# A change to a kernel

A Trainium2 kernel in raw Bass. Each change is traced through the code before it is run; then its result is given, and at the end why.

## The inputs

From the reference program:

~~~python
D_MODEL = 1024
BATCH = 1
SEQ = 256
DEPTH = 1
HEAD_DIM = 64
N_Q_HEADS = D_MODEL // HEAD_DIM
N_KV_HEADS = N_Q_HEADS // 4
Q_PER_KV = N_Q_HEADS // N_KV_HEADS
ATTN_WIDTH = N_Q_HEADS * HEAD_DIM
KV_WIDTH = N_KV_HEADS * HEAD_DIM
WINDOW = 128
ATTN_BLOCK = 128
ROPE_THETA = 10000.0
CONV_WIDTH = D_MODEL
CONV_KERNEL = 3
N_BRANCH = 2
IN_WIDTH = ATTN_WIDTH + 2 * KV_WIDTH + 3 * CONV_WIDTH + N_BRANCH * D_MODEL
N_EXPERTS = 32
TOP_K = 4
D_FF = D_MODEL
SWIGLU_LIMIT = 7.0
SWIGLU_ALPHA = 1.702
MOE_BLOCK = 128
RMS_EPS = 1e-5
kernel_name = "hybrid_swa_shortconv_moe_block"
_drawn_inputs = setup_inputs
def setup_inputs(seed: int = 0) -> dict:
    key = jax.random.key(seed)
    ks = jax.random.split(key, 20)
    f32 = jnp.float32
    nrm = lambda k, shape, s: jax.random.normal(k, shape, f32) * s
    L = DEPTH
    return {
        "x": nrm(ks[0], (BATCH, SEQ, D_MODEL), 1.0),
        "g_mix": 1.0 + nrm(ks[1], (L, D_MODEL), 0.02),
        "w_in": nrm(ks[2], (L, D_MODEL, IN_WIDTH), D_MODEL ** -0.5),
        "b_in": nrm(ks[3], (L, IN_WIDTH), 0.02),
        "sinks": nrm(ks[4], (L, N_Q_HEADS), 0.5),
        "w_conv": nrm(ks[5], (L, CONV_KERNEL, CONV_WIDTH), CONV_KERNEL ** -0.5),
        "w_attn_o": nrm(ks[6], (L, ATTN_WIDTH, D_MODEL), ATTN_WIDTH ** -0.5),
        "w_conv_o": nrm(ks[7], (L, CONV_WIDTH, D_MODEL), CONV_WIDTH ** -0.5),
        "w_out": nrm(ks[8], (L, D_MODEL, D_MODEL), D_MODEL ** -0.5),
        "g_ffn": 1.0 + nrm(ks[9], (L, D_MODEL), 0.02),
        "w_router": nrm(ks[10], (L, D_MODEL, N_EXPERTS), D_MODEL ** -0.5),
        "b_router": nrm(ks[11], (L, N_EXPERTS), 0.01),
        "w_gate": nrm(ks[12], (L, N_EXPERTS, D_MODEL, D_FF), D_MODEL ** -0.5),
        "b_gate": nrm(ks[13], (L, N_EXPERTS, D_FF), 0.02),
        "w_up": nrm(ks[14], (L, N_EXPERTS, D_MODEL, D_FF), D_MODEL ** -0.5),
        "b_up": nrm(ks[15], (L, N_EXPERTS, D_FF), 0.02),
        "w_down": nrm(ks[16], (L, N_EXPERTS, D_FF, D_MODEL), D_FF ** -0.5),
        "b_down": nrm(ks[17], (L, N_EXPERTS, D_MODEL), 0.02),
        "g_final": 1.0 + nrm(ks[18], (D_MODEL,), 0.02),
    }
def setup_inputs(seed=0):
    import zlib
    import numpy as np
    out = dict(_drawn_inputs(seed))
    spreads = {}
    factors = {'sinks': 4.911, 'b_gate': 6.776, 'b_up': 8.0, 'b_down': 6.53, 'g_final': 2.902}
    for name, (base, spread) in spreads.items():
        noise = np.random.default_rng([zlib.crc32(name.encode()), seed]).standard_normal(out[name].shape)
        drawn = base * np.exp(spread * noise) if base else spread * noise
        out[name] = __import__('jax').numpy.asarray(drawn.astype(out[name].dtype))
    for name, factor in factors.items():
        out[name] = (out[name] * factor).astype(out[name].dtype)
    return out
~~~

## The kernel

This version passes the check below. Parts that the changes do not touch are left out, as marked.

~~~python
from contextlib import ExitStack
import concourse.bass as bass
import numpy as np
from concourse import mybir
F32 = mybir.dt.float32
F32R = mybir.dt.float32r
BF16 = mybir.dt.bfloat16
I32 = mybir.dt.int32
U32 = mybir.dt.uint32
ALU = mybir.AluOpType
ACT = mybir.ActivationFunctionType
AX = mybir.AxisListType
P = 128
D = 1024
KB = D // P
T = 256
TT = T // P
HD = 64
NQ = D // HD
NKV = NQ // 4
NE = 32
TOPK = 4
EPS = 1e-5
LIMIT, ALPHA = 7.0, 1.702
CW = 64
CAP = 64
NJ = T * TOPK // CAP - 1
NK = T // CAP - 1
NEVER = 999.0
MASKED = -3.0e38
PW = 256
BQ = D // 4
NIN = 6 * NKV + 2
NP1 = NIN + 12
RING1 = 3
RUN = 4
RUNS = KB // RUN
RING = 36 // RUN
AREAS = RUN // 2
PHYS = [5, 2, 3, 4, 1, 0, 6, 7, 8]
EARLY = 4
EP = 3 * RUNS
UNROLL = 3
MID = NE // UNROLL // 2
HALVED = (EP - 1, RING, NE * EP - 3, NE * EP - 1)
SSQ0 = 2 + 2 * NKV
RSTD0 = 3
WARM, KEEP_WARM = 4, 2
assert EP * UNROLL % RING == 0 and NE % UNROLL == 2
C_ID, C_COL, C_FIRST = 0, 128, 136
C_TRI, C_ONE, C_M0, C_M1 = 136, 264, 392, 520
C_IOTA = 776
C_COS, C_SIN = 840, 1096
C_UP = 1352
C_SEL = 1416
C_W = 1448
def shape_constants():
    c = np.zeros((P, C_W), np.float32)
    p = np.arange(P)
    c[:, C_ID:C_ID + P] = np.eye(P)
    c[:, C_TRI:C_TRI + P] = p[:, None] < p[None, :]
    c[:, C_ONE:C_ONE + P] = 1.0
    c[:, C_M0:C_M0 + P] = np.where(p[None, :] <= p[:, None], 0.0, MASKED)
    dist = p[:, None] + P - np.arange(2 * P)[None, :]
    c[:, C_M1:C_M1 + 2 * P] = np.where((dist >= 0) & (dist < P), 0.0, MASKED)
    c[:, C_IOTA:C_IOTA + CW] = np.where(np.arange(CW) < CAP, np.arange(CW) - NEVER, -5 * T - NEVER)
    half = HD // 2
# ... lines 68 to 77 left out
    def __init__(self, eng, sem):
        self.eng, self.sem, self.n, self.base = eng, sem, 0, 0
    def link(self, ins):
        ins.then_inc(self.sem, 1)
        self.n += 1
        self.eng.wait_ge(self.sem, self.base + self.n)
    def begin_loop(self, i, per_turn):
        self.at, self.per_turn, self.before = self.n, per_turn, self.base
        self.base = self.before + i * per_turn
    def end_loop(self, turns):
        assert self.n - self.at == self.per_turn, (self.n - self.at, self.per_turn)
        self.base = self.before
        self.n = self.at + self.per_turn * turns
def hybrid_block(nc, A, out):
    ctx = ExitStack()
    with ctx:
        def sb(name, shape, dt=F32):
            return ctx.enter_context(nc.sbuf_tensor(name, shape, dt))
        def sem(name):
            return ctx.enter_context(nc.semaphore(name))
# ... lines 98 to 116 left out
        G = sb("G", [P, TT, CW], BF16)
        tri16 = sb("tri16", [P, 2 * P], BF16)
        pos = sb("pos", [P, TT, NE + 1])
        wgt = sb("wgt", [P, TT, NE + 1])
        Mf = sb("Mf", [P, TT, NE])
        Mb = sb("Mb", [P, TT, NE], BF16)
        cnt = sb("cnt", [P, NE])
        novt = sb("novt", [P, 1], I32)
        psum = ctx.enter_context(nc.psum_tensor("psum", [P, 8, 512], F32))
        def slot(s):
            return ring[:, s // AREAS, (s % AREAS) * KB * PW:(s % AREAS + 1) * KB * PW]
        def parts(name, at, shape):
            return nc.alloc_sbuf_tensor_at(name, shape, F32R, offset=at)
        def at_slot(s):
            return ring_at + s * KB * PW * 4
        normed_at, mt_at = at_slot(16), at_slot(17)
        normed = nc.alloc_sbuf_tensor_at("normed", [P, TT, D], F32, offset=normed_at)
        mt = nc.alloc_sbuf_tensor_at("mt", [P, KB, T], F32, offset=mt_at)
        hH, hL = parts("hH", at_slot(4), [P, KB, T]), parts("hL", at_slot(5), [P, KB, T])
        zH, zL = parts("zH", at_slot(6), [P, KB, T]), parts("zL", at_slot(7), [P, KB, T])
        aH, aL = parts("aH", at_slot(8), [P, KB, T]), parts("aL", at_slot(9), [P, KB, T])
        w2 = parts("w2", at_slot(12), [P, 2, 2, 2, KB, P])
        wH, wL = w2[:, :, 0], w2[:, :, 1]
        mH, mL = parts("mH", mt_at, [P, KB, T]), parts("mL", normed_at, [P, KB, T])
        ga = mt
        gc = normed.rearrange("p t (k c) -> p (t k) c", c=T)
        kz = slot(3).rearrange("p (g h t) -> p g h t", g=NKV, h=2)
        h2k = h2b.rearrange("p a t (k i) -> p a (t k) i", k=KB)
        kd = kz.rearrange("p g h t -> p (g h) t")
        kcur = kd[:, 2 * NKV - 1, :]
        ph1 = nc.alloc_sbuf_tensor_at("ph1", [P, 3072], F32, offset=ph1_at)
        kT = ph1[:, 0:512].rearrange("p (b t) -> p b t", b=2)
        V = ph1[:, 512:1024].rearrange("p (a c) -> p a c", a=TT)
        vcur = ph1[:, 1024:1152].rearrange("p (a c) -> p a c", a=TT)
        q = ph1[:, 1152:1664].rearrange("p (b t) -> p b t", b=2)
        sm = work[:, 0:1536]
        pT = work[:, 1536:3072].rearrange("p (n q) -> p n q", q=P)
        raw = work[:, 3072:3584].rearrange("p (b t) -> p b t", b=2)
        swp = work[:, 3584:4096].rearrange("p (b t) -> p b t", b=2)
# ... lines 156 to 161 left out
        S = work[:, 256:512]
# ... lines 163 to 193 left out
        ident, tri, ones = cst[:, C_ID:C_ID + P], cst[:, C_TRI:C_TRI + P], cst[:, C_ONE:C_ONE + P]
        iota = cst[:, C_IOTA:C_IOTA + CW]
        count_up = cst[:, C_UP:C_UP + CW]
        g1T, bT, wcT, g2T = parT[:, 0:8], parT[:, 8:60], parT[:, 60:84], parT[:, 84:92]
        piece_full = [sem(f"piece_full{s}") for s in range(RING1)]
        slot_full = [sem(f"slot_full{s}") for s in range(RING)]
        weights_used = sem("weights_used")
        half_full, half_used = [sem(f"half_full{p}") for p in HALVED], sem("half_used")
        x_in = [sem(f"x_in{t}") for t in range(TT)]
        par_in, cst_in, rest_in, small_in = sem("par_in"), sem("cst_in"), sem("rest_in"), sem("small_in")
        seed_ready = sem("seed_ready")
        picked, pick_ready = sem("picked"), sem("pick_ready")
        bias_in, bias_cut, bias_rest, bias_out = sem("bias_in"), sem("bias_cut"), sem("bias_rest"), sem("bias_out")
        dve_step, act_step, pool_step = sem("dve_step"), sem("act_step"), sem("pool_step")
        ssq_ready, ms_ready, rstd_ready, normed_ready = (sem("ssq_ready"), sem("ms_ready"), sem("rstd_ready"),
                                                         sem("normed_ready"))
        par_turned, par_ready, x_turned, hT_ready = sem("par_turned"), sem("par_ready"), sem("x_turned"), sem("hT_ready")
        blocks_done = sem("blocks_done")
        wH_ready, first_high = sem("wH_ready"), sem("first_high")
        wL0_ready, wL1_ready = sem("wL0_ready"), sem("wL1_ready")
        hH_ready, zH_ready, zL_ready, aH_ready = sem("hH_ready"), sem("zH_ready"), sem("zL_ready"), sem("aH_ready")
        msum_ready, mH_ready = sem("msum_ready"), sem("mH_ready")
        raw_ready, kz_ready, kcur_ready = sem("raw_ready"), sem("kz_ready"), sem("kcur_ready")
        rotated = sem("rotated")
        bank6_read = sem("bank6_read")
        cc_ready, u_ready, vcur_ready = sem("cc_ready"), sem("u_ready"), sem("vcur_ready")
        z_ready, gates_ready = sem("z_ready"), sem("gates_ready")
        scores_ready, max_ready, p_ready, exp_ready = (sem("scores_ready"), sem("max_ready"), sem("p_ready"),
                                                       sem("exp_ready"))
        pT_turned, pT_ready, o_ready = sem("pT_turned"), sem("pT_ready"), sem("o_ready")
        branch_read, merged_ready, x1_ready = sem("branch_read"), sem("merged_ready"), sem("x1_ready")
        x1_turned, xT_ready, logits_ready = sem("x1_turned"), sem("xT_ready"), sem("logits_ready")
        xg_ready, high_ready, rest_ready, mid_ready, low_ready = (sem("xg_ready"), sem("high_ready"), sem("rest_ready"),
                                                                  sem("mid_ready"), sem("low_ready"))
        Gr_ready, slot_r_done, slot_r_ready = sem("Gr_ready"), sem("slot_r_done"), sem("slot_r_ready")
        shifted_ready, topexp_ready, M_ready, ranks_ready = (sem("shifted_ready"), sem("topexp_ready"),
                                                             sem("M_ready"), sem("ranks_ready"))
# ... lines 231 to 241 left out
        def pieces(w):
            return w.rearrange("(k p) n -> p k n", p=P)
# ... lines 244 to 246 left out
        KCOL, VCOL = D // PW, D // PW + 1
        first = (D + 512) // PW
        CB, CC, CX, GA, GC = (first + 4 * n for n in range(5))
        body_cols = [0, CC, CX, CB, GA, GC]
        def phys(r):
            return PHYS[r]
        block = ctx.enter_context(nc.Block())
        @block.sync
        def _(sp):
            def load1(s, src):
                sp.dma_start(slot(s).rearrange("p (k n) -> p k n", k=KB), src).then_inc(piece_full[s], 16)
            for t in range(TT):
                sp.dma_start(xres[:, t, :], A["x"][0, t * P:(t + 1) * P, :]).then_inc(x_in[t], 16)
# ... lines 260 to 267 left out
            def load_run(e, p, r):
                s = phys(p % RING)
                src = experts[r // RUNS][bass.ds(e, 1), :, r % RUNS, :, :]
                sp.dma_start(ring[:, s, :], src.rearrange("a p r n -> p (a r n)")).then_inc(slot_full[s], 16)
            def load_halves(e, p, r, wait):
                s = phys(p % RING)
                src = experts[r // RUNS][e:e + 1, :, r % RUNS, :, :]
                for h, at in enumerate((slice(0, RUN // 2), slice(RUN // 2, RUN))):
                    wait(h)
                    sp.dma_start(ring[:, s, h * RUN * D // 2:(h + 1) * RUN * D // 2],
                                 src[:, :, at, :].rearrange("a p r n -> p (a r n)"),
                                 ).then_inc((half_full[HALVED.index(p)], slot_full[s])[h], 16)
            def slot_split(n):
                sp.wait_ge(wL0_ready, n + (1 - RING1))
                sp.wait_ge(wL1_ready, n + (1 - RING1))
            ahead = [(0, 1), (0, 2), (0, 3), (0, 4), (0, 5), (1, 0)]
            with sp.Fori(0, NKV - 1) as i:
# ... lines 285 to 287 left out
            def place_bias(part):
                if part < 2:
                    sp.wait_ge(bias_cut, part + 1)
                else:
                    sp.wait_ge(bias_rest, 2)
                for quarter in range(4):
                    sp.dma_start(bias3[(2 - part) * NE:(3 - part) * NE, :, quarter * BQ:(quarter + 1) * BQ],
                                 bcut[quarter:P:4, part, :, :]).then_inc(bias_out, 16)
# ... lines 296 to 299 left out
            for nth, src in enumerate(tail):
                if n == NP1 - 2:
                    sp.wait_ge(blocks_done, 2 * (NIN + 2 * NKV - 1))
                    load_run(0, 2, 2)
                if n == NP1 - 1:
                    sp.wait_ge(blocks_done, 2 * (NIN + 2 * NKV))
                    load_run(0, 3, 3)
                if nth == 1:
# ... lines 308 to 319 left out
                if n == NIN + 5:
                    sp.wait_ge(blocks_done, 2 * NIN)
                    load_run(0, 1, 1)
            def load_expert(e, c, wait):
                for r in range(EP):
                    if isinstance(e, int) and e * EP + r in HALVED:
                        load_halves(e, e * EP + r, r, lambda h: wait(r, h))
                    elif wait(r, phys((c * EP + r) % RING)):
                        load_run(e, c * EP + r, r)
            def expert_turn(it, first):
                for c in range(UNROLL):
                    def wait(r, s):
# ... lines 332 to 342 left out
                        else:
                            for area in range(s * AREAS, (s + 1) * AREAS):
                                if area < RING1:
                                    slot_split(max(n for n in range(NP1) if n % RING1 == area) + RING1)
                                elif area == RING1:
                                    sp.wait_ge(blocks_done, 2 * NIN)
                                else:
                                    sp.wait_ge(blocks_done, 2 * (NP1 - 1 if area < 14 else NP1))
                        return True
                    load_expert(it * UNROLL + c, c, wait)
# ... lines 353 to 376 left out
        @block.tensor
        def _(pe):
            def bank(b, lo=0, n=512):
                return psum[:, b, lo:lo + n]
            def project_T(b, n, par, src, between=None):
                high, low = src
                for m in range(2):
                    if m and between is not None:
                        between()
                    pe.wait_ge(wH_ready, n * 2 + (m + 1))
                    for k in range(KB):
                        for x in (low, high):
                            pe.matmul(bank(b, m * T, T), wH[:, par, m, k, :], x[:, k, :], start=(k == 0 and x is low),
                                      stop=False)
                    pe.wait_ge((wL0_ready, wL1_ready)[m], n + 1)
                    for k in range(KB):
                        mm = pe.matmul(bank(b, m * T, T), wL[:, par, m, k, :], high[:, k, :], start=False, stop=(k == KB - 1))
                    mm.then_inc(blocks_done, 1)
            def project(b, n, par, src, between=None, late=None):
                high, low = src
                pe.wait_ge(wH_ready, n * 2 + 2)
                def block(t, ks):
                    for k, x, w in [(k, x, wH) for k in ks for x in (low, high)] + [(k, high, wL) for k in ks]:
                        if True:
                            if w is wL and k == ks[0] and t == 0:
                                pe.wait_ge(wL0_ready, n + 1)
                                pe.wait_ge(wL1_ready, n + 1)
                            mm = pe.matmul(bank(b[t], t * PW, PW).rearrange("p (m n) -> p m n", m=2),
                                           x[:, k, t * P:(t + 1) * P], w[:, par, :, k, :],
                                           start=(k == 0 and x is low), stop=(k == KB - 1 and w is wL))
                    return mm
                if late is not None:
                    for t in range(TT):
                        block(t, range(KB - 2))
                    late()
                for t in range(TT):
                    if t and between is not None:
                        between()
                    mm = block(t, range(KB) if late is None else range(KB - 2, KB))
                mm.then_inc(blocks_done, 2)
            def turn_normed(done):
                for t in range(TT):
                    pe.wait_ge(normed_ready, t + 1)
                    for k in range(KB):
                        tr = pe.transpose(bank(3 + k // 2, (k % 2) * T + t * P, P), normed[:, t, k * P:(k + 1) * P], ident)
                        if t == TT - 1 and k % 2:
                            tr.then_inc(done, 1)
            def project_first(banks, src):
                high, low = src
                for k in range(KB):
# ... lines 427 to 432 left out
                for m in range(2):
                    pe.wait_ge((wL0_ready, wL1_ready)[m], 1)
                    for k in range(KB):
                        mm = pe.matmul(bank(banks[m], 0, T), wL[:, 0, m, k, :], high[:, k, :], start=False, stop=(k == KB - 1))
                    mm.then_inc(blocks_done, 1)
            pe.wait_ge(kz_ready, 1)
            for n in range(WARM):
# ... lines 440 to 450 left out
            with pe.Fori(0, NKV) as i:
                project_T(2, i * 6 + 2, 0, (hH, hL))
                project_T(0, i * 6 + 3, 1, (hH, hL))
                def scores():
                    pe.wait_ge(rotated, i + 2)
                    pe.wait_ge(kcur_ready, i + 1)
                    for m in range(2):
# ... lines 458 to 461 left out
                    for m in range(2):
                        for h in range(2):
                            a = slice(64 * h, 64 * h + 64)
                            mm = pe.matmul(bank(4 + h, m * T, T), q[a, m, P:2 * P], kcur[a, :], start=True,
                                           stop=True, tile_position=(64 * h, 0))
                    mm.then_inc(scores_ready, 1)
                project_T(1, i * 6 + 4, 0, (hH, hL), scores)
                pe.wait_ge(raw_ready, i + 2)
# ... lines 470 to 479 left out
                project_T(1, i * 6 + 7, 1, (hH, hL))
                pe.wait_ge(vcur_ready, i + 1)
                pe.wait_ge(pT_ready, i * 2 + 2)
                pe.wait_ge(bank6_read, i + 1)
                o = psum[:, 6, :].rearrange("p (m t s) -> p m t s", m=2, t=TT)
                for h in range(2):
                    pe.matmul(o[64 * h:64 * h + 64, :, 0, :], vcur[:, 0, :], pT[:, 2 * h:2 * h + 2, :], start=True, stop=True,
                              tile_position=(0, 64 * h))
                for kb in range(2):
                    for h in range(2):
                        mm = pe.matmul(o[64 * h:64 * h + 64, :, 1, :], vcur[:, kb, :],
                                       pT[:, 4 + 4 * h + kb:4 + 4 * h + kb + 3:2, :], start=(kb == 0), stop=(kb == 1),
                                       tile_position=(0, 64 * h))
                mm.then_inc(o_ready, 1)
                pe.wait_ge(z_ready, i + 1)
                pe.wait_ge(gates_ready, i * 2 + 2)
            n = NIN
            for i in range(NKV):
                for src in ((zH, zL), (aH, aL)):
                    if n >= NIN + 3:
                        pe.wait_ge(branch_read, n - NIN - 2)
                    if i == 0 and src[0] is zH:
                        pe.wait_ge(zL_ready, NKV)
                    elif i == 0:
                        pe.wait_ge(bank6_read, NKV + 1)
                    project_T(n % 3, n, n % 2, src)
                    n += 1
            def turn_x1(i):
                pe.wait_ge(x1_ready, i + 1)
                if i == 3:
                    pe.wait_ge(xT_ready, 1)
                for k in range(2):
                    for t in range(TT):
                        at = i * PW + k * P
                        tr = pe.transpose(bank(3 + i % 3, k * T + t * P, P), xres[:, t, at:at + P], ident)
                tr.then_inc(x1_turned, 1)
            def route(i):
                pe.wait_ge(xT_ready, i + 1)
                for k in range(2 * i, 2 * i + 2):
                    for t in range(TT):
                        mm = pe.matmul(bank(7 - t, 0, NE), xT[:, k, t * P:(t + 1) * P], wr[:, k, :],
                                       start=(k == 0), stop=(k == KB - 1))
                if i == NKV - 1:
                    mm.then_inc(logits_ready, 1)
            pe.wait_ge(merged_ready, NKV - 1)
            for i in range(NKV):
                if i == 3:
                    pe.wait_ge(x1_ready, 1)
                project((n % 3, 5 if i == 0 else n % 3), n, n % 2, (mH, mL), None if i == 0 else lambda: turn_x1(i - 1),
                        (lambda: pe.wait_ge(merged_ready, NKV)) if i == 0 else None)
                n += 1
                if i >= 1:
# ... lines 532 to 540 left out
            pe.matmul(bank(7, 128, NE), one16, Mb[:, 0, :], start=True, stop=False)
            pe.matmul(bank(7, 128, NE), one16, Mb[:, 1, :], start=False, stop=True).then_inc(ranks_ready, 1)
            pe.matmul(bank(2), ident, cst[:, 0:512], start=True, stop=True)
            def gather(nth, between=None):
                pe.wait_ge(G_ready, nth + 1)
                for k in range(KB):
                    if k == KB // 2 and between is not None:
                        between()
                    for t in range(TT):
                        for part in range(3):
                            mm = pe.matmul(bank(6, k * CW, CW), h2b[:, part, t, k * P:(k + 1) * P], G[:, t, :],
                                           start=(t == 0 and part == 0), stop=(t == TT - 1 and part == 2))
                mm.then_inc(gathered, 1)
            def spread_r(nth, b=7):
                pe.wait_ge(Gr_ready, nth + 1)
                for t in range(TT):
                    mm = pe.matmul(bank(b, 256, CW), ones, Gr[:, t, :], start=(t == 0), stop=(t == TT - 1))
                mm.then_inc(slot_r_done, 1)
            def wide(b, src, first_p, uses, bias_of, base=None, between=None):
                if bias_of is not None:
                    for h in range(2):
                        pe.matmul(psum[64 * h:64 * h + 64, b, :], chosen[:, :], bias3[:, bias_of, h * 512:(h + 1) * 512],
                                  start=True, stop=False, tile_position=(0, 64 * h))
                for run in range(RUNS):
# ... lines 565 to 576 left out
                    for k2 in range(RUN):
# ... lines 578 to 584 left out
                        if base == 0 and p == 0 and k2 == RUN // 2 - 1:
                            mm.then_inc(half_used, 1)
                    mm.then_inc(weights_used, 1)
            def scatter(nth, chunk, fresh=False):
                pe.wait_ge(ysb_ready, chunk)
                pe.wait_ge(S_ready, chunk)
                for t in range(TT):
                    for h in range(2):
                        pe.matmul(bank(2 * t + h), S[64 * h:64 * h + 64, t * P:(t + 1) * P],
                                  ysb[64 * h:64 * h + 64, :], start=fresh, stop=False, skip_group_check=True,
                                  tile_position=(64 * h, 0)).then_inc(scattered, 1)
            def turn_weights(j):
                pe.wait_ge(Gw_ready, j + 1)
                for t in range(TT):
                    tr = pe.transpose(bank(4, t * P, P), Gw[:, t, :, :].rearrange("p h c -> p (h c)"), ident)
                tr.then_inc(S_turned, 1)
            def turn_act(j):
                pe.wait_ge(act_ready, j + 1)
                for b in range(4):
                    tr = pe.transpose(bank(5, b * P, P), act_runs[:, b // RUN, :, b % RUN], ident)
                tr.then_inc(act_turned, 1)
            def turn_wgt():
                pe.wait_ge(wgt_ready, 1)
                for t in range(TT):
                    tr = pe.transpose(bank(3, t * P, P)[0:NE], wgt[:, t, 0:NE], ident)
                tr.then_inc(wT_turned, 1)
            def spread_down_bias():
                pe.wait_ge(bdn_in, 16)
                pe.wait_ge(x1_ready, NKV)
                for t in range(TT):
                    for h in range(2):
                        pe.matmul(bank(2 * t + h), ident, xres[:, t, h * 512:(h + 1) * 512], start=False, stop=False,
                                  skip_group_check=True)
                        pe.matmul(bank(2 * t + h), wT[:, t * P:(t + 1) * P], bdn[:, h * 512:(h + 1) * 512], start=False,
                                  stop=False, skip_group_check=True).then_inc(scattered, 1)
            def at(j, n):
                return isinstance(j, int) and j == n
# ... lines 622 to 652 left out
            def uses_in(it):
                return lambda p: it * (16 * UNROLL * EP // RING) + 16 * (p // RING + 1)
            def group(it):
                for c in range(UNROLL):
                    expert(it * UNROLL + c, c, uses_in(it))
# ... lines 658 to 694 left out
            with pe.If(nov > 0):
# ... lines 696 to 698 left out
                for t in range(TT):
                    mm = pe.matmul(psum[0:NE, 6, 256:257], Mf[:, t, :], cst[:, C_ONE:C_ONE + 1], start=(t == 0),
                                   stop=(t == TT - 1))
                mm.then_inc(ov_pe, 1)
                pe.wait_ge(ov_dve, 1)
                pe.matmul(psum[0:NE, 6, 300:301], tri[0:NE, 0:NE], ovn, start=True, stop=True).then_inc(ov_pe, 1)
                pe.wait_ge(ov_dve, 2)
                pe.matmul(psum[0:1, 6, 320:320 + NJ], cst[0:NE, C_COL:C_COL + 1], ovE, start=True, stop=True)
                for t in range(TT):
                    pe.matmul(bank(6, 352 + t * NJ, NJ), wT[:, t * P:(t + 1) * P], ovE, start=True, stop=True)
                for t in range(TT):
                    pe.matmul(bank(6, 352 + (2 + t) * NJ, NJ), posT[:, t * P:(t + 1) * P], ovE, start=True, stop=False)
                    mm = pe.matmul(bank(6, 352 + (2 + t) * NJ, NJ), ones[0:NE, :], ovK, start=False, stop=True)
                mm.then_inc(ov_pe, 1)
                with pe.Fori(0, nov) as j:
                    def uses(p):
                        return j * 16 + 16 * ((NE * EP - 1 - p) // RING + 2)
# ... lines 716 to 727 left out
        def _(act_e):
# ... lines 729 to 733 left out
            def square_sums(col):
                for t in range(TT):
                    nc.scalar.activation(normed[:, t, :], xres[:, t, :], ACT.Square,
                                         accum_out=small[:, col + t:col + t + 1]).then_inc(ssq_ready, 1)
            def split_high(n, s, uses, par, fresh=False, rise=1):
                act_e.wait_ge(piece_full[s], uses)
                for m in range(2):
                    if not fresh:
                        act_e.wait_ge(blocks_done, n * 2 + (m - 3))
                    nc.scalar.copy(wH[:, par, m, :, :],
                                   slot(s).rearrange("p (k n) -> p k n", k=KB)[:, :, m * P:(m + 1) * P],
                                   ).then_inc(wH_ready, rise if m == 0 else 1)
            def split_high_in_turn(i, c):
                split_high(i * 6 + (2 + c), (2 + c) % RING1, i * 32 + 16 * ((2 + c) // RING1 + 1), c % 2)
# ... lines 748 to 760 left out
            split_high(2, 2, 16, 0)
            act_e.wait_ge(blocks_done, 2)
            for b in range(2):
                ins = nc.scalar.activation(raw[:, b, :], psum[:, (7, 1)[b], 0:T], ACT.Identity,
# ... lines 765 to 767 left out
            act_e.wait_ge(kz_ready, 1)
            act_e.wait_ge(rotated, 1)
            for odd in range(2):
                for h in range(2):
                    nc.scalar.copy(kd[64 * h:64 * h + 64, odd:NKV:2, :], kT[64 * odd:64 * odd + 64, :, :]).then_inc(kz_ready, 1)
            with act_e.Fori(0, NKV) as i:
                act_e.wait_ge(blocks_done, i * 12 + 6)
                act_e.wait_ge(rotated, i + 1)
                for b in range(2):
                    ins = nc.scalar.activation(raw[:, b, :], psum[:, 2, b * T:(b + 1) * T], ACT.Identity,
                                               bias=bT[:, bass.ds(i * 2 + b, 1)])
                ins.then_inc(raw_ready, 1)
                split_high_in_turn(i, 2)
                act_e.wait_ge(blocks_done, i * 12 + 8)
                for b in range(2):
                    ins = nc.scalar.activation(ccs[:, b, :], psum[:, 0, b * T:(b + 1) * T], ACT.Identity,
# ... lines 784 to 797 left out
                act_e.wait_ge(z_ready, i + 1)
                nc.scalar.copy(zH[:, bass.ds(i * 2, 2), :], ycv).then_inc(zH_ready, 1)
                for which, b, col, due in ((ga, 0, GA, 7), (gc, 1, GC, 8)):
                    act_e.wait_ge(blocks_done, i * 12 + 2 * due)
                    for m in range(2):
                        ins = nc.scalar.activation(which[:, bass.ds(i * 2 + m, 1), :].rearrange("p a t -> p (a t)"),
                                                   psum[:, b, m * T:(m + 1) * T], ACT.Sigmoid,
                                                   bias=bT[:, bass.ds(i * 2 + (2 * col + m), 1)])
                    ins.then_inc(gates_ready, 1)
                    if which is ga:
                        split_high_in_turn(i, 6)
                        act_e.wait_ge(pT_turned, i + 1)
                        nc.scalar.copy(pT[:, 0:4, :].rearrange("p n q -> p (n q)"), psum[:, 3, :]).then_inc(pT_ready, 1)
                        nc.scalar.copy(pT[:, 4:12, :].rearrange("p n q -> p (n q)"),
                                       psum[:, 4:6, :].rearrange("p b n -> p (b n)")).then_inc(pT_ready, 1)
                act_e.wait_ge(o_ready, i + 1)
                nc.scalar.copy(aH[:, bass.ds(i * 2, 2), :].rearrange("p m t -> p (m t)"),
                               psum[:, 6, :]).then_inc(aH_ready, 1)
                act_e.wait_ge(u_ready, i + 1)
                split_high_in_turn(i, 7)
            for n in range(NIN, NIN + 2 * NKV):
                if n in (NIN + 2, NIN + 4):
                    part = (n - NIN - 2) // 2
                    if part == 0:
                        act_e.wait_ge(bias_in, 16 * 2)
                    else:
                        act_e.wait_ge(bias_rest, 1)
                    nc.scalar.copy(bcut[:, part, :, :], bias).then_inc(bias_cut, 1)
                if n > NIN:
                    split_high(n + 1, (n + 1) % RING1, 16 * ((n + 1) // RING1 + 1), (n + 1) % 2)
                i, second = (n - NIN) // 2, (n - NIN) % 2
                if second and i < NKV:
                    act_e.wait_ge(msum_ready, i + 1)
                    nc.scalar.copy(mH[:, 2 * i:2 * i + 2, :], raw).then_inc(mH_ready, 1)
            def cut_high(i):
                act_e.wait_ge(xg_ready, i + 1)
                at = slice(32 * i, 32 * i + 32)
                nc.scalar.copy(h2k[:, 0, :, at], xg[:, i % 2].rearrange("p t k i -> p (t k) i")).then_inc(high_ready, 1)
            def cut_mid(i):
                act_e.wait_ge(rest_ready, i + 1)
                at = slice(32 * i, 32 * i + 32)
                nc.scalar.copy(h2k[:, 1, :, at], xg[:, i % 2].rearrange("p t k i -> p (t k) i")).then_inc(mid_ready, 1)
            def copy_r(nth, b=7):
                act_e.wait_ge(slot_r_done, nth + 1)
                nc.scalar.copy(slot_r, psum[:, b, 256:256 + CW]).then_inc(slot_r_ready, 1)
            def split_piece(n):
                split_high(n, n % RING1, 16 * (n // RING1 + 1), n % 2)
            def turn_piece(i):
                act_e.wait_ge(x1_turned, i + 1)
                nc.scalar.copy(xT[:, 2 * i:2 * i + 2, :].rearrange("p k t -> p (k t)"),
                               psum[:, 3 + i % 3, :]).then_inc(xT_ready, 1)
            n = NIN + 2 * NKV
            split_piece(n + 1)
            act_e.wait_ge(bias_out, 16 * 12)
            for i in range(NKV):
# ... lines 853 to 861 left out
                cut_mid(i)
            act_e.wait_ge(blocks_done, 2 * NP1)
            act_e.dma_start(gbc[:, :], A["g_final"].rearrange("(a d) -> a d", a=1).partition_broadcast(P)).then_inc(gfin_in, 16)
            act_e.wait_ge(shifted_ready, 1)
            nc.scalar.activation(below, below, ACT.Exp).then_inc(topexp_ready, 1)
            def take_act(j, to=aT):
                act_e.wait_ge(act_turned, j + 1)
                nc.scalar.copy(to.rearrange("p (h b) c -> p b h c", h=2),
                               psum[:, 5, :].rearrange("p (b h c) -> p b h c", b=4, h=2)).then_inc(aT_ready, 1)
            def take_y(used):
                act_e.wait_ge(weights_used, used)
                nc.scalar.copy(ysb, psum[:, 7, :]).then_inc(ysb_ready, 1)
            def squash(j):
                act_e.wait_ge(gmin_ready, j + 1)
                nc.scalar.activation(sg, gm, ACT.Sigmoid, scale=ALPHA).then_inc(sig_ready, 1)
# ... lines 877 to 879 left out
            act_e.wait_ge(wT_turned, 1)
            nc.scalar.copy(wT[:, :], psum[0:NE, 3, 0:256]).then_inc(wT_ready, 1)
            for j in range(UNROLL):
                if j == 0:
# ... lines 884 to 923 left out
        def _(dve):
            v = nc.vector
            steps = Steps(dve, dve_step)
            def ms(col):
                v.tensor_scalar(small[:, col + 2:col + 4], small[:, col:col + 2], 1.0 / D, EPS, ALU.mult,
                                ALU.add).then_inc(ms_ready, 1)
            def rotate(dst):
                for quarter in range(4):
                    a, b = 32 * quarter, 32 * (quarter ^ 1)
                    ins = v.tensor_copy(swp[a:a + 32, :, :], raw[b:b + 32, :, :])
                steps.link(ins)
                cos = cst[:, C_COS:C_COS + T].unsqueeze(1).broadcast_to([P, 2, T])
                sin = cst[:, C_SIN:C_SIN + T].unsqueeze(1).broadcast_to([P, 2, T])
                v.tensor_tensor(dst, raw, cos, ALU.mult)
                steps.link(v.tensor_tensor(swp, swp, sin, ALU.mult))
                v.tensor_tensor(dst, dst, swp, ALU.add).then_inc(rotated, 1)
            def split_low(n, par):
                if isinstance(n, int) and n == 0:
                    dve.wait_ge(first_high, 2)
                else:
                    dve.wait_ge(wH_ready, n * 2 + 2)
                s = (n if isinstance(n, int) else par[0]) % RING1
                p2 = n % 2 if isinstance(n, int) else par[1]
                v.tensor_tensor(wL[:, p2, 1, :, :], slot(s).rearrange("p (k n) -> p k n", k=KB)[:, :, P:2 * P],
                                wH[:, p2, 1, :, :].bitcast(F32), ALU.subtract).then_inc(wL1_ready, 1)
            def split_low_in_turn(i, c):
                split_low(i * 6 + (2 + c), (2 + c, c % 2))
# ... lines 951 to 955 left out
            for t in range(TT):
                dve.wait_ge(ssq_ready, t + 1)
                v.tensor_scalar(small[:, 2 + t:3 + t], small[:, t:t + 1], 1.0 / D, EPS, ALU.mult, ALU.add).then_inc(ms_ready, 1)
            for t in range(TT):
                dve.wait_ge(rstd_ready, t + 1)
# ... lines 961 to 977 left out
            rotate(kT)
            dve.wait_ge(blocks_done, 4)
            dve.wait_ge(small_in, 16 * 4)
            v.tensor_tensor(V, psum[:, 6, :].rearrange("p (t c) -> p t c", t=TT), bv.unsqueeze(1).broadcast_to([P, TT, PW]),
                            ALU.add).then_inc(bank6_read, 1)
            for h in range(2):
                ins = v.tensor_copy(sinks.rearrange("p (i h m) -> p i h m", h=2, m=2)[:, :, h, :],
# ... lines 985 to 989 left out
            with dve.Fori(0, NKV) as i:
# ... lines 991 to 1012 left out
                v.tensor_scalar(small[:, 16:24], small[:, 8:16], -1.0, None, ALU.mult).then_inc(max_ready, 1)
                dve.wait_ge(blocks_done, i * 12 + 10)
                dve.wait_ge(cc_ready, i + 1)
                for b in range(2):
# ... lines 1017 to 1033 left out
                v.tensor_tensor(s1, s1, small[:, 44:48].unsqueeze(2).broadcast_to([P, 4, T]), ALU.mult).then_inc(p_ready, 1)
                dve.wait_ge(blocks_done, i * 12 + 12)
                for b in range(2):
                    ins = v.scalar_tensor_tensor(ycv[:, b, :],
# ... lines 1038 to 1047 left out
                dve.wait_ge(zL_ready, i + 1)
                steps.end_loop(NKV)
            dve.wait_ge(gates_ready, 2 * NKV)
            n = NIN
            flat = lambda x: x.rearrange("p m t -> p (m t)")
            for i in range(NKV):
                if i:
                    dve.wait_ge(merged_ready, i)
                if i == 1:
                    dve.wait_ge(bias_cut, 1)
                    v.tensor_tensor(bias, bias, bcut[:, 0, :, :], ALU.subtract).then_inc(bias_rest, 1)
                if i == 2:
                    dve.wait_ge(bias_cut, 2)
                    dve.wait_ge(bias_rest, 1)
                    v.tensor_tensor(bcut[:, 2, :, :], bias, bcut[:, 1, :, :], ALU.subtract).then_inc(bias_rest, 1)
                for gate, tmp in ((gc, raw), (ga, swp)):
                    split_low(n + 1, None)
                    dve.wait_ge(blocks_done, 2 * (n + 1))
                    v.tensor_tensor(flat(tmp), psum[:, n % 3, :], flat(gate[:, 2 * i:2 * i + 2, :]), ALU.mult).then_inc(branch_read, 1)
                    n += 1
                dve.wait_ge(branch_read, 2 * (i + 1))
                v.tensor_tensor(raw, raw, swp, ALU.add).then_inc(msum_ready, 1)
                dve.wait_ge(mH_ready, i + 1)
                v.tensor_tensor(mL[:, 2 * i:2 * i + 2, :], raw, mH[:, 2 * i:2 * i + 2, :].bitcast(F32),
                                ALU.subtract).then_inc(merged_ready, 1)
            dve.wait_ge(merged_ready, NKV)
            sums = small[:, 12:20].rearrange("p (t i) -> p t i", t=TT)
            def scale_x1(i):
                if i >= 2:
                    dve.wait_ge(low_ready, i - 1)
                dve.wait_ge(x1_ready, i + 1)
                for t in range(TT):
                    at = slice(i * PW, (i + 1) * PW)
                    ins = v.tensor_tensor(xg[:, i % 2, t].rearrange("p k i -> p i k"),
                                          xres[:, t, at].rearrange("p (i k) -> p i k", k=KB),
                                          gbc[:, at].rearrange("p (i k) -> p i k", k=KB), ALU.mult)
                ins.then_inc(xg_ready, 1)
            def rest_of(i):
                dve.wait_ge(high_ready, i + 1)
                dve.wait_ge(xg_ready, i + 1)
                flat = xg[:, i % 2].rearrange("p t k i -> p (t k) i")
                v.tensor_tensor(flat, flat, h2k[:, 0, :, 32 * i:32 * i + 32], ALU.subtract).then_inc(rest_ready, 1)
            split_low(n + 1, None)
            dve.wait_ge(gffn_in, 16)
            for i in range(NKV):
                dve.wait_ge(blocks_done, 2 * (n + 1))
                for t in range(TT):
                    xs = xres[:, t, i * PW:(i + 1) * PW]
# ... lines 1096 to 1111 left out
            v.scalar_tensor_tensor(small[:, 8:10], sums[:, :, NKV - 1:NKV].rearrange("p t i -> p (t i)"), 1.0 / D, small[:, 6:8],
                                   ALU.mult, ALU.add).then_inc(ms_ready, 1)
            scale_x1(NKV - 1)
            dve.wait_ge(rstd_ready, 3)
# ... lines 1116 to 1134 left out
            def one_hot(nth, table, at):
                if not (isinstance(nth, int) and nth == 0):
                    dve.wait_ge(gathered, nth)
                for t in range(TT):
                    ins = v.tensor_scalar(G[:, t, :], iota, table[:, t, at], None, ALU.is_equal)
                ins.then_inc(G_ready, 1)
                if not (isinstance(nth, int) and nth == 0):
                    dve.wait_ge(slot_r_done, nth)
                for t in range(TT):
                    ins = v.tensor_scalar(Gr[:, t, :], iota, table[:, t, at], small[:, 10 + t:11 + t], ALU.is_equal, ALU.mult)
                ins.then_inc(Gr_ready, 1)
# ... lines 1146 to 1153 left out
            def one_hot_weights(j, table, weights, at):
                for t in range(TT):
                    ins = v.tensor_scalar(Gw[:, t, :, :], iota.unsqueeze(1).broadcast_to([P, 2, CW]), table[:, t, at],
                                          weights[:, t, at], ALU.is_equal, ALU.mult)
                ins.then_inc(Gw_ready, 1)
            def swiglu(j, used):
                dve.wait_ge(weights_used, used + RUNS)
                v.tensor_scalar(gm, psum[:, 4, :], LIMIT, None, ALU.min).then_inc(gmin_ready, 1)
                dve.wait_ge(gmin_ready, j + 1)
                dve.wait_ge(sig_ready, j + 1)
                steps.link(v.tensor_tensor(gm, gm, sg, ALU.mult))
                dve.wait_ge(weights_used, used + 2 * RUNS)
                steps.link(v.tensor_scalar(uc, psum[:, 5, :], LIMIT, -LIMIT, ALU.min, ALU.max))
                v.scalar_tensor_tensor(act, uc, 1.0, gm, ALU.add, ALU.mult).then_inc(act_ready, 1)
            def take_weights(j):
                dve.wait_ge(S_turned, j + 1)
                v.tensor_copy(S, psum[:, 4, 0:256]).then_inc(S_ready, 1)
            def take_xe(nth, used=None):
                dve.wait_ge(gathered, nth + 1)
                dve.wait_ge(slot_r_ready, nth + 1)
                if used is not None:
                    dve.wait_ge(weights_used, used)
                v.tensor_tensor(xe, psum[:, 6, :].rearrange("p (k c) -> p k c", k=KB),
                                slot_r.unsqueeze(1).broadcast_to([P, KB, CW]), ALU.mult).then_inc(xe_ready, 1)
# ... lines 1178 to 1206 left out
            with dve.If(nov > 0):
# ... lines 1208 to 1211 left out
                steps.link(ins)
                v.tensor_reduce(ovn, ovF, AX.X, ALU.add).then_inc(ov_dve, 1)
                dve.wait_ge(ov_pe, 2)
                v.tensor_copy(ovo, psum[0:NE, 6, 300:301])
# ... lines 1216 to 1238 left out
            def times_gain(b):
                dve.wait_ge(ssq_ready, SSQ0 + b + 1)
                t, at = b // 2, slice((b % 2) * 512, (b % 2 + 1) * 512)
                v.tensor_tensor(normed[:, t, at], psum[:, b, :], gbc[:, at], ALU.mult).then_inc(x2g_ready, 1)
            def mean_square(t):
                dve.wait_ge(ssq_ready, SSQ0 + 2 * t + 2)
                v.tensor_scalar(small[:, 48 + t:49 + t], small[:, 44 + 2 * t:45 + 2 * t], small[:, 45 + 2 * t:46 + 2 * t], EPS,
                                ALU.add, ALU.add).then_inc(ms_ready, 1)
            times_gain(0)
            mean_square(0)
# ... lines 1249 to 1256 left out
        def _(pool):
            g = nc.gpsimd
            def rstd(nth, col):
                pool.wait_ge(ms_ready, nth)
                g.tensor_tensor(small[:, col + 4:col + 6], small[:, col + 2:col + 4],
                                cst[:, C_COL + 1:C_COL + 2].broadcast_to([P, 2]), ALU.pow).then_inc(rstd_ready, 1)
            g.memset(kz, 0.0).then_inc(kz_ready, 1)
            pool.wait_ge(cst_in, 16)
            for t in range(TT):
                pool.wait_ge(ms_ready, t + 1)
                g.tensor_tensor(small[:, 4 + t:5 + t], small[:, 2 + t:3 + t], cst[:, C_COL + 1:C_COL + 2],
                                ALU.pow).then_inc(rstd_ready, 1)
            def split_low(n, s, par):
                if isinstance(n, int) and n == 0:
                    pool.wait_ge(first_high, 1)
                else:
                    pool.wait_ge(wH_ready, n * 2 + 1)
                g.tensor_tensor(wL[:, par, 0, :, :], slot(s).rearrange("p (k n) -> p k n", k=KB)[:, :, 0:P],
                                wH[:, par, 0, :, :].bitcast(F32), ALU.subtract).then_inc(wL0_ready, 1)
# ... lines 1276 to 1292 left out
            def low_of(i):
                pool.wait_ge(mid_ready, i + 1)
                at = slice(32 * i, 32 * i + 32)
                g.tensor_tensor(h2k[:, 2, :, at], xg[:, i % 2].rearrange("p t k i -> p (t k) i"), h2k[:, 1, :, at],
                                ALU.subtract).then_inc(low_ready, 1)
# ... lines 1298 to 1304 left out
            def choose(e, nth):
                if nth is not None:
                    pool.wait_ge(act_turned, nth)
                g.tensor_copy(chosen[:, :], pick[:, bass.ds(e, 1)].broadcast_to([3 * NE, CW])).then_inc(picked, 1)
# ... lines 1309 to 1323 left out
_INS = ["x", "g_mix", "w_in", "b_in", "sinks", "w_conv", "w_attn_o", "w_conv_o", "w_out", "g_ffn", "w_router", "b_router",
        "w_gate", "b_gate", "w_up", "b_up", "w_down", "b_down", "g_final"]
def kernel(**inputs):
# ... lines 1327 to 1332 left out
    for name, a in given.items():
        arrays[f"in_{name}"] = a
        args[name] = nc.dram_tensor(f"in_{name}", a.shape, mybir.dt.from_np(a.dtype), kind="ExternalInput").ap()
    out = nc.dram_tensor("out_0", (1, T, D), F32, kind="ExternalOutput").ap()
# ... lines 1337 to 1340 left out
~~~

## The check

Each version is built for the chip and then run in the instruction-level simulator with its race detector on. The run must end, and the outputs must be finite and agree with the reference within bounds. A version can fail by a data race, a semaphore race, a deadlock, NaN or inf, wrong values, a read of memory that it has not written, or a refusal by the build. The simulator fills memory that was never written with NaN and refuses most reads of bytes that still belong to an earlier tile.

## Change 1, to the kernel above

~~~diff
--- before.py
+++ after.py
@@ -46,6 +46,7 @@
 SSQ0 = 2 + 2 * NKV
 RSTD0 = 3
 WARM, KEEP_WARM = 4, 2
+PAIRS = ((4, 5), (0, 1), (2, 3))
 assert EP * UNROLL % RING == 0 and NE % UNROLL == 2
 C_ID, C_COL, C_FIRST = 0, 128, 136
 C_TRI, C_ONE, C_M0, C_M1 = 136, 264, 392, 520
@@ -133,8 +134,8 @@
         normed = nc.alloc_sbuf_tensor_at("normed", [P, TT, D], F32, offset=normed_at)
         mt = nc.alloc_sbuf_tensor_at("mt", [P, KB, T], F32, offset=mt_at)
         hH, hL = parts("hH", at_slot(4), [P, KB, T]), parts("hL", at_slot(5), [P, KB, T])
-        zH, zL = parts("zH", at_slot(6), [P, KB, T]), parts("zL", at_slot(7), [P, KB, T])
-        aH, aL = parts("aH", at_slot(8), [P, KB, T]), parts("aL", at_slot(9), [P, KB, T])
+        zz, aa = parts("zz", at_slot(6), [P, 2, KB, T]), parts("aa", at_slot(8), [P, 2, KB, T])
+        zH, zL, aH, aL = zz[:, 0], zz[:, 1], aa[:, 0], aa[:, 1]
         w2 = parts("w2", at_slot(12), [P, 2, 2, 2, KB, P])
         wH, wL = w2[:, :, 0], w2[:, :, 1]
         mH, mL = parts("mH", mt_at, [P, KB, T]), parts("mL", normed_at, [P, KB, T])
@@ -209,6 +210,7 @@
                                                          sem("normed_ready"))
         par_turned, par_ready, x_turned, hT_ready = sem("par_turned"), sem("par_ready"), sem("x_turned"), sem("hT_ready")
         blocks_done = sem("blocks_done")
+        low_taken = sem("low_taken")
         wH_ready, first_high = sem("wH_ready"), sem("first_high")
         wL0_ready, wL1_ready = sem("wL0_ready"), sem("wL1_ready")
         hH_ready, zH_ready, zL_ready, aH_ready = sem("hH_ready"), sem("zH_ready"), sem("zL_ready"), sem("aH_ready")
@@ -392,6 +394,19 @@
                     for k in range(KB):
                         mm = pe.matmul(bank(b, m * T, T), wL[:, par, m, k, :], high[:, k, :], start=False, stop=(k == KB - 1))
                     mm.then_inc(blocks_done, 1)
+            def project_both(b, n, par, both, between=None):
+                for m in range(2):
+                    if m and between is not None:
+                        between()
+                    pe.wait_ge(wH_ready, n * 2 + (m + 1))
+                    for k in range(KB):
+                        pe.matmul(bank(b[m]).rearrange("p (x t) -> p x t", x=2), wH[:, par, m, k, :], both[:, :, k, :],
+                                  start=(k == 0), stop=(k == KB - 1))
+                    pe.wait_ge((wL0_ready, wL1_ready)[m], n + 1)
+                    for k in range(KB):
+                        mm = pe.matmul(bank(b[m], 0, T), wL[:, par, m, k, :], both[:, 0, k, :], start=False, stop=(k == KB - 1),
+                                       skip_group_check=True)
+                    mm.then_inc(blocks_done, 1)
             def project(b, n, par, src, between=None, late=None):
                 high, low = src
                 pe.wait_ge(wH_ready, n * 2 + 2)
@@ -495,14 +510,17 @@
                 pe.wait_ge(gates_ready, i * 2 + 2)
             n = NIN
             for i in range(NKV):
-                for src in ((zH, zL), (aH, aL)):
+                for src in (zz, aa):
                     if n >= NIN + 3:
                         pe.wait_ge(branch_read, n - NIN - 2)
-                    if i == 0 and src[0] is zH:
+                    if i == 0 and src is zz:
                         pe.wait_ge(zL_ready, NKV)
                     elif i == 0:
                         pe.wait_ge(bank6_read, NKV + 1)
-                    project_T(n % 3, n, n % 2, src)
+                    if n < NIN + 2 * NKV - 1:
+                        project_both(PAIRS[n % 3], n, n % 2, src)
+                    else:
+                        project_T(PAIRS[n % 3][0], n, n % 2, (aH, aL))
                     n += 1
             def turn_x1(i):
                 pe.wait_ge(x1_ready, i + 1)
@@ -815,6 +833,9 @@
                                psum[:, 6, :]).then_inc(aH_ready, 1)
                 act_e.wait_ge(u_ready, i + 1)
                 split_high_in_turn(i, 7)
+            def sum_high(i):
+                act_e.wait_ge(msum_ready, i + 1)
+                nc.scalar.copy(mH[:, 2 * i:2 * i + 2, :], raw).then_inc(mH_ready, 1)
             for n in range(NIN, NIN + 2 * NKV):
                 if n in (NIN + 2, NIN + 4):
                     part = (n - NIN - 2) // 2
@@ -826,9 +847,17 @@
                 if n > NIN:
                     split_high(n + 1, (n + 1) % RING1, 16 * ((n + 1) // RING1 + 1), (n + 1) % 2)
                 i, second = (n - NIN) // 2, (n - NIN) % 2
-                if second and i < NKV:
-                    act_e.wait_ge(msum_ready, i + 1)
-                    nc.scalar.copy(mH[:, 2 * i:2 * i + 2, :], raw).then_inc(mH_ready, 1)
+                if i and not second:
+                    sum_high(i - 1)
+                if not second:
+                    act_e.wait_ge(rotated, NKV + 1)
+                    if i:
+                        act_e.wait_ge(merged_ready, i)
+                if n < NIN + 2 * NKV - 1:
+                    for m in range(2):
+                        act_e.wait_ge(blocks_done, 2 * n + m + 1)
+                        nc.scalar.copy((raw, swp)[second][:, m, :], psum[:, PAIRS[n % 3][m], T:2 * T]).then_inc(low_taken, 1)
+            sum_high(NKV - 1)
             def cut_high(i):
                 act_e.wait_ge(xg_ready, i + 1)
                 at = slice(32 * i, 32 * i + 32)
@@ -1063,7 +1092,12 @@
                 for gate, tmp in ((gc, raw), (ga, swp)):
                     split_low(n + 1, None)
                     dve.wait_ge(blocks_done, 2 * (n + 1))
-                    v.tensor_tensor(flat(tmp), psum[:, n % 3, :], flat(gate[:, 2 * i:2 * i + 2, :]), ALU.mult).then_inc(branch_read, 1)
+                    a, b = PAIRS[n % 3]
+                    if n < NIN + 2 * NKV - 1:
+                        dve.wait_ge(low_taken, 2 * (n - NIN + 1))
+                        steps.link(v.tensor_tensor(tmp, psum[:, a:b + 1, 0:T], tmp, ALU.add))
+                    summed = flat(tmp) if n < NIN + 2 * NKV - 1 else psum[:, a, :]
+                    v.tensor_tensor(flat(tmp), summed, flat(gate[:, 2 * i:2 * i + 2, :]), ALU.mult).then_inc(branch_read, 1)
                     n += 1
                 dve.wait_ge(branch_read, 2 * (i + 1))
                 v.tensor_tensor(raw, raw, swp, ALU.add).then_inc(msum_ready, 1)
~~~

### Trace

1. Diff hunks in order.
- `PAIRS = ((4, 5), (0, 1), (2, 3))` names bank pairs indexed by `n % 3`.
- `zz` and `aa` replace four tensors at slots 6 and 8; `zH, zL, aH, aL` become views.
- `low_taken` is a new semaphore.
- `project_both` is new PE code: one 512-wide matmul per k for high and low, then `wL` onto the lower half.
- The PE branch loop uses pairs, with `project_T` in one bank for the last piece.
- ACT: the `mH` copy becomes `sum_high`, moved to the next even `n`; new copies go from PSUM to `raw`/`swp`.
- DVE: a wait on `low_taken`, a linked add, then the gate product from `tmp`.

2. Do the merged tensors cover the same bytes? One slot is KB·PW·4 = 8·256·4 = 8192 bytes, and one half of `zz` is KB·T·4 = 8192 bytes. So `zz[:, 1]` starts at slot 7 and `aa[:, 1]` at slot 9, as before. `both[:, :, k, :]` is [128, 2, 256], stepping along the free dimension, F32R like `wH`. Its 512 columns match the moving limit and fill one bank exactly. The writers `aH[:, bass.ds(i * 2, 2), :]` now slice an access pattern; `bT[:, bass.ds(...)]` slices one in the same way. Nothing is lost here.

3. Are the sums right? For pair (b0, b1), bank b[m] columns 0..255 receive wH·high and columns 256..511 receive wH·low. `start=(k == 0)` clears the bank's bits, and that write sets all 512 columns. The `wL` matmuls write `bank(b[m], 0, T)` with `start=False`, so they accumulate where the bits are set. The Trainium skill's PSUM page says `last_mm` has no effect, so the earlier `stop` does not block this, and `skip_group_check=True` covers the group check. DVE adds `psum[:, a:b+1, 0:T]`, [128, 2, 256], to `tmp`, which holds columns T:2T for m = 0 and 1. The result is high·(wH+wL) + low·wH, the three products of `project_T`.

4. Who used the banks before the first trips? NIN = 26. n=26 takes (2,3), n=27 (4,5), n=28 (0,1), n=29 (2,3), n=30 (4,5), n=31 (0,1), n=32 (2,3); n=33 takes bank 4 alone. Banks 3, 4 and 5 held the turned probabilities; ACT copies them before `pT_ready` reaches 8, and PE waits on `pT_ready, i * 2 + 2` in the last turn. Banks 0 and 1 held the gates, closed by `pe.wait_ge(gates_ready, i * 2 + 2)`. Bank 2 held q, closed by `raw_ready`; any CB use of it (its matmul line is left out) feeds `ycv`, closed by `z_ready`. The first trips find free banks.

5. Is reuse ordered for both readers? For n=29, PE waits on `branch_read, n - NIN - 2` = 1, incremented by the DVE product for n=26. Before it DVE waited on `low_taken` 2, both ACT copies, and linked its add. n=32 waits for 4, covering n=29. n=33 waits for 5, covering n=30, which held bank 4. So one count covers ACT's reads too.

6. Can ACT read a bank PE is still writing? PE increments `blocks_done` on the last `wL` matmul of each m. ACT waits on 2n+m+1: for n=26 that is 53, then 54. At 53 PE goes on in bank 3 while ACT reads bank 2. DVE touches banks 2 and 3 only after 54 and `low_taken` 2, so ACT and DVE do not meet in a bank. PE's next two pieces use other pairs.

7. Does the following `project` collide? n=34 writes banks 34%3 = 1 and 5 after `pe.wait_ge(merged_ready, NKV - 1)` = 3. Merge 3 follows the reads of n=30 and n=31, the last users of banks 5 and 1. DVE may still be reading bank 4 (n=33) or (2,3) (n=32), and neither is touched. n=35 writes bank 2 after the `late` wait on merged 4. `turn_x1` writes banks 3, 4 and 5 after that as well.

8. Are `raw` and `swp` free when ACT writes them? At i=0 ACT waits on `rotated, NKV + 1` = 5: one rotation for kT and four in the loop. The counting add is the last reader of both buffers. Other views of `work` may overlap in left-out lines; PE's n=26 waits for z_ready 4, zL_ready 4, pT_ready 8 and o_ready's inputs before blocks_done 53. For i ≥ 1 ACT waits on `merged_ready, i`. DVE's `mL` subtraction is then done reading `raw`, and `swp` was read before `msum_ready`. Merge i also follows `mH_ready`, so ACT's own earlier read of `raw` is complete. DVE's in-place add reads ACT's data after `low_taken` 2(n-25); the product follows `steps.link`. In-place with one PSUM and one SBUF input is legal for VectorE.

9. Does the moved `sum_high` create a cycle? First trips:
- ACT n=26 copies at 53 and 54.
- ACT n=27 splits 28 (blocks 53, 54), then copies at 55 and 56; DVE reaches `msum_ready` 1.
- ACT n=28 does the bias cut and splits 29 (blocks 55, 56), then `sum_high(0)` and merged 1, then copies at 57 and 58.
- DVE i=1 needs `bias_cut` 1 and wH_ready 60 for `split_low(29)`; both come before `sum_high(0)`.

10. Middle trip: ACT n=30 waits on `bias_rest` 1, which DVE gives after merged 1. It then splits 31, needing blocks 60, which is PE n=29, needing `branch_read` 1 and DVE's `split_low(29)`. Both are past. DVE i=2 wants `bias_cut` 2, issued before `sum_high(1)`. For n=31 PE needs `split_low(31)`, which follows merged 2, which needs `sum_high(1)` at ACT n=30. ACT waits for block 63 only at n=31, so no circle forms.

11. Last trips: ACT n=32 splits 33 (blocks 63, 64), does `sum_high(2)`, waits for merged 3 and copies at 65 and 66. ACT n=33 splits 34 (blocks 65, 66) and makes no copies. `low_taken` ends at 14; DVE's largest wait is 2·7 = 14. DVE n=33 reads `psum[:, 4, :]`, which matches `PAIRS[0][0]`. `sum_high(3)` stands after the loop and meets msum 4; `split_piece(35)` follows.

12. Could SP block this? Only `bias_rest` 2 now has an added predecessor, `split_high(31)`, which needs piece 31. Where SP issues `place_bias(2)` among the pieces is left out, so nothing is held against it.

13. Do the step counts still hold? The new `steps.link` calls lie after `steps.end_loop(NKV)` in a Python loop, each adding one increment and one to `n`; later bases take the current `n`. No per-turn count includes them.

14. Are the expert loads safe over `zz` and `aa`? Run 2 goes to phys 3 (slots 6, 7) after blocks_done 66, and n=32 is the last reader of z. Run 3 goes to slots 8 and 9 after 68, when n=33 is done.

15. No fault follows. The riskiest new access is ACT's write of `raw` and `swp` for the next pair while DVE merges; `act_e.wait_ge(merged_ready, i)` closes it. What remains is the left-out SP order and `work` aliases. The forecast is a pass.

Verdict before the run: it passes the check (chance of passing: 87 in 100).

### Result

The version passed the check. It also gave the right result on a Trainium2 chip.

## Why change 1 passed

A near version failed with a data race:

~~~text
PsumBankConflict: PSUM bank conflict (core 0): Activation READ(psum) and the earlier PE WRITE(psum) both use PSUM bank 3, partitions 0-31, and nothing orders them: the earlier instruction is PE instruction #1407 and engine Activation is only synchronized with PE instructions through #1399.
Prior Instruction I-1057 :  PE Matmult out=[dt.float32@psum_set+1536:[[4096, 128], [1, 256]]] in=[dt.float32r@zz_53_set+1792:[[4096, 128], [1, 256]], dt.float32r@w2_55_set+3968:[[8192, 128], [1, 128]]] start_tensor_calc=False stop_tensor_calc=True tile_size=(128, 128) tile_position=(0, 0)  update:S[blocks_done]++1
[cut]
~~~

From that version to this one (the hunks that bear on the fault; 4 others are left out):

~~~diff
--- before.py
+++ after.py
@@ -401,8 +401,6 @@
                     pe.wait_ge(wH_ready, n * 2 + (m + 1))
                     for k in range(KB):
-                        mm = pe.matmul(bank(b[m]).rearrange("p (x t) -> p x t", x=2), wH[:, par, m, k, :], both[:, :, k, :],
-                                       start=(k == 0), stop=(k == KB - 1))
-                    if m:
-                        mm.then_inc(low_done, 1)
+                        pe.matmul(bank(b[m]).rearrange("p (x t) -> p x t", x=2), wH[:, par, m, k, :], both[:, :, k, :],
+                                  start=(k == 0), stop=(k == KB - 1))
                     pe.wait_ge((wL0_ready, wL1_ready)[m], n + 1)
                     for k in range(KB):
@@ -853,7 +854,8 @@
                     if i:
                         act_e.wait_ge(merged_ready, i)
-                act_e.wait_ge(low_done, n - NIN + 1)
-                a, b = PAIRS[n % 3]
-                nc.scalar.copy((raw, swp)[second], psum[:, a:b + 1:b - a, T:2 * T]).then_inc(low_taken, 1)
+                if n < NIN + 2 * NKV - 1:
+                    for m in range(2):
+                        act_e.wait_ge(blocks_done, 2 * n + m + 1)
+                        nc.scalar.copy((raw, swp)[second][:, m, :], psum[:, PAIRS[n % 3][m], T:2 * T]).then_inc(low_taken, 1)
             sum_high(NKV - 1)
             def cut_high(i):
~~~

The easiest break is ACT reading the low half (`T:2T`) of a bank while PE still adds `wL` products to its other half. Disjoint columns do not help: by the Trainium skill's PSUM page two engines must stay apart per bank and quadrant. The line that keeps it right is `act_e.wait_ge(blocks_done, 2 * n + m + 1)`. Its increment sits on the last `wL` matmul of that m, so PE has finished the bank.

The near version waited on `low_done`, incremented by the last high-and-low matmul of m = 1, before the `wL` matmuls. The message fits. PSUM offset 1536 = 3·512 is bank 3. `zz` offset 1792 = 7·256 is the high half at k = 7. `w2` offset 3968 = 2048 + 1024 + 7·128 is `wL`, par 0, m = 1, k = 7. The gap from #1399 to #1407 is 8 = KB, the eight `wL` matmuls, so #1399 is very likely the one carrying `low_done`. The piece is likely n = 26, the first even n with pair (2, 3). Only ACT's wait and its increment decide this; in the version that passed, the copy is also split per bank, so bank 2 can be read while PE works in bank 3.

The trace in hindsight. The forecast was right. Step 6 decided it: 53 and 54 are the counts after each bank's last `wL` matmul, and DVE follows 54 and `low_taken` 2.

Step 8 is false in "The counting add is the last reader of both buffers": that add reads `dst` and `swp`; `raw` is last read by `v.tensor_tensor(dst, raw, cos, ALU.mult)`, earlier on DVE.

Step 12 is false in "Only `bias_rest` 2 now has an added predecessor": `bias_rest` 1 follows merged 1, hence `sum_high(0)`, which now stands after `split_high(29)`.

Steps 4, 8 and 12 leaned on left-out lines (CB matmuls, `work` aliases, SP order). The pass settles those doubts for this build.

To carry over. When another engine starts reading part of a PSUM bank earlier, check that its wait covers the last matmul into that bank and quadrant (by an increment on it or on a later matmul), including matmuls that write only other columns.
